# A change to a kernel

A Trainium2 kernel in Tile. Each change is traced through the code before it is run; then its result is given, and at the end why.

## The inputs

From the reference program:

~~~python
D_MODEL = 1024
BATCH = 1
SEQ = 2048
DEPTH = 1
N_META = 16
D_SSD = D_MODEL
SSD_HEAD_DIM = 64
SSD_HEADS = D_SSD // SSD_HEAD_DIM
SSD_GROUPS = 4
SSD_STATE = 128
SSD_CONV_K = 4
SSD_CHUNK = 128
SSD_CONV_DIM = D_SSD + 2 * SSD_GROUPS * SSD_STATE
GLA_HEADS = 4
GLA_DK = D_MODEL // 2
GLA_DV = D_MODEL
GLA_HEAD_K = GLA_DK // GLA_HEADS
GLA_HEAD_V = GLA_DV // GLA_HEADS
GLA_GATE_RANK = 16
GLA_GATE_TEMP = 16.0
GLA_CHUNK = 64
N_BRANCH = 2
D_BRANCH = D_MODEL
IN_WIDTHS = (
    D_SSD,
    SSD_CONV_DIM,
    SSD_HEADS,
    GLA_DK,
    GLA_DK,
    GLA_DV,
    GLA_DV,
    GLA_GATE_RANK,
    N_BRANCH * D_MODEL,
)
N_IN = sum(IN_WIDTHS)
EPS = 1e-6
kernel_name = "hybrid_ssd_gla_gated_merge"
_drawn_inputs = setup_inputs
def setup_inputs(seed: int = 0) -> dict:
    key = jax.random.key(seed)
    ks = jax.random.split(key, 16)
    f32 = jnp.float32
    nrm = jax.random.normal
    x = nrm(ks[0], (BATCH, SEQ, D_MODEL), f32)
    meta_tokens = nrm(ks[1], (N_META, D_MODEL), f32)
    norm_w = 1.0 + 0.02 * nrm(ks[2], (DEPTH, D_MODEL), f32)
    w_in = nrm(ks[3], (DEPTH, D_MODEL, N_IN), f32) * D_MODEL ** -0.5
    conv_w = nrm(ks[4], (DEPTH, SSD_CONV_K, SSD_CONV_DIM), f32) * SSD_CONV_K ** -0.5
    conv_b = 0.02 * nrm(ks[5], (DEPTH, SSD_CONV_DIM), f32)
    dt_init = jnp.exp(jax.random.uniform(ks[6], (DEPTH, SSD_HEADS), f32,
                                         minval=math.log(1e-3), maxval=math.log(1e-1)))
    dt_bias = dt_init + jnp.log(-jnp.expm1(-dt_init))
    a_log = jnp.log(jax.random.uniform(ks[7], (DEPTH, SSD_HEADS), f32, minval=1.0, maxval=16.0))
    d_skip = 1.0 + 0.1 * nrm(ks[8], (DEPTH, SSD_HEADS), f32)
    ssd_norm_w = 1.0 + 0.02 * nrm(ks[9], (DEPTH, D_SSD), f32)
    gla_gate_w2 = nrm(ks[10], (DEPTH, GLA_GATE_RANK, GLA_DK), f32) * GLA_GATE_RANK ** -0.5
    gla_gate_b = 0.5 * nrm(ks[11], (DEPTH, GLA_DK), f32)
    gla_norm_w = 1.0 + 0.02 * nrm(ks[12], (DEPTH, GLA_HEAD_V), f32)
    w_branch = nrm(ks[13], (DEPTH, N_BRANCH, D_BRANCH, D_MODEL), f32) * D_BRANCH ** -0.5
    w_out = nrm(ks[14], (DEPTH, D_MODEL, D_MODEL), f32) * D_MODEL ** -0.5
    final_norm_w = 1.0 + 0.02 * nrm(ks[15], (D_MODEL,), f32)
    return {"x": x, "meta_tokens": meta_tokens, "norm_w": norm_w, "w_in": w_in,
            "conv_w": conv_w, "conv_b": conv_b, "dt_bias": dt_bias, "a_log": a_log,
            "d_skip": d_skip, "ssd_norm_w": ssd_norm_w, "gla_gate_w2": gla_gate_w2,
            "gla_gate_b": gla_gate_b, "gla_norm_w": gla_norm_w, "w_branch": w_branch,
            "w_out": w_out, "final_norm_w": final_norm_w}
def setup_inputs(seed=0):
    import zlib
    import numpy as np
    out = dict(_drawn_inputs(seed))
    spreads = {}
    factors = {'norm_w': 3.013,
     'conv_b': 19.448,
     'ssd_norm_w': 200.0,
     'gla_norm_w': 106.192,
     'final_norm_w': 23.433,
     'd_skip': 62.073}
    for name, (base, spread) in spreads.items():
        noise = np.random.default_rng([zlib.crc32(name.encode()), seed]).standard_normal(out[name].shape)
        drawn = base * np.exp(spread * noise) if base else spread * noise
        out[name] = __import__('jax').numpy.asarray(drawn.astype(out[name].dtype))
    for name, factor in factors.items():
        out[name] = (out[name] * factor).astype(out[name].dtype)
    return out
~~~

## The kernel

This version passes the check below. Parts that the changes do not touch are left out, as marked.

~~~python
from contextlib import ExitStack
import concourse.bass as bass
import concourse.tile as tile
from concourse import mybir
from concourse._compat import with_exitstack
F32 = mybir.dt.float32
F32R = mybir.dt.float32r
BF16 = mybir.dt.bfloat16
U8 = mybir.dt.uint8
AF = mybir.ActivationFunctionType
ALU = mybir.AluOpType
P = 128
D = 1024
KT = 8
META = 16
BLK = 512
NCH = BLK // P
SG = 4
GH = 4
NH = 16
EPS = 1e-6
NWR = 4
NSQ = 5
NT4 = 5
NACT = 8
NC1 = 6
LEVELS = (64, 32, 16, 8, 4, 2)
NMSK = len(LEVELS) + 1
QSCALE = 128.0 ** -0.5
ITEMP = 1.0 / 16.0
T_SSD = 0
T_GLA = 16
T_GATE = 32
@with_exitstack
def trunk_kernel(ctx: ExitStack, tc: tile.TileContext, xm, xmt, w_feat, w_tok, w_zm, w_br, w_o,
# ... lines 36 to 40 left out
    def mk(pool, shape, dt, tag, **kw):
        cnt[0] += 1
        return pool.tile(shape, dt, tag=tag, name=f"{tag}_{cnt[0]}", **kw)
    base = ctx.enter_context(tc.tile_pool(name="base", bufs=1))
    wdram = ctx.enter_context(tc.tile_pool(name="wdram", bufs=1, space=bass.MemoryType.DRAM))
    dpool = ctx.enter_context(tc.tile_pool(name="dpool", bufs=2, space=bass.MemoryType.DRAM))
    mhalf = base.tile([P, 4], F32, name="mhalf")
    nc.vector.memset(mhalf, -0.5)
    def left(name):
        return wdram.tile([P, BLK], F32, tag=name, name=name, bufs=1)
    u_left = [[left(f"u_{b}_{kt}") for kt in range(KT)] for b in range(nblk)]
    y_left = [[[left(f"y{n}_{b}_{kt}") for kt in range(KT)] for b in range(nblk)] for n in range(2)]
    HB = BLK // 2
    UNIT = 2 * BLK
    nsb = seq // UNIT
    def make_sums(pool, tag, nb, braw, sums, j, c, store):
# ... lines 57 to 62 left out
        for o, x, y in ((b11, b12, b11), (b12, b22, b12), (b22, b22, b11), (b21, b21, b22)):
            nc.gpsimd.tensor_tensor(o, x, y, op=ALU.subtract)
        if store is None:
            for dst, src in zip(sums, pair):
                late_store(dst[j][:, :, cs], src, 2)
# ... lines 68 to 73 left out
    def late_store(dst, src, lag=1):
        stores.setdefault(step_no[0] + lag, []).append((dst, src))
    def new_sums(name):
        return [[wdram.tile([P, 2, BLK], F32, tag=f"{name}_t{i}_{j}", name=f"{name}_t{i}_{j}", bufs=1)
                 for j in range(4)] for i in range(2)]
    def braw_u(s):
        return lambda k, t: u_left[2 * s + t][k]
    def braw_y(n, s):
        return lambda k, t: y_left[n][2 * s + t][k]
    def braw_o(k, t):
        return w_o[t, :, k * BLK:(k + 1) * BLK]
# ... lines 85 to 98 left out
    upool = first.enter_context(tc.tile_pool(name="upool", bufs=2))
    wpool = first.enter_context(tc.tile_pool(name="wpool", bufs=3))
    bpool = first.enter_context(tc.tile_pool(name="bpool", bufs=1))
    wk = first.enter_context(tc.tile_pool(name="wk", bufs=2))
    sm = first.enter_context(tc.tile_pool(name="sm", bufs=4))
    const = first.enter_context(tc.tile_pool(name="const", bufs=1))
    pj = first.enter_context(tc.tile_pool(name="pj", bufs=3, space=bass.MemoryType.PSUM))
    pt = first.enter_context(tc.tile_pool(name="pt", bufs=3, space=bass.MemoryType.PSUM))
    pc = first.enter_context(tc.tile_pool(name="pc", bufs=2, space=bass.MemoryType.PSUM))
    def bank(pool, tag):
        return mk(pool, [P, 512], F32, tag)
    cst = const.tile([P, 4, P], F32, name="cst")
    ident = cst[:, 0, :]
    tri = cst[:, 1, :]
    tris = cst[:, 2:4, :]
    pv = const.tile([P, 118], F32, name="pv")
# ... lines 115 to 121 left out
    ones_r = const.tile([P, P], F32R, name="ones_r")
    ones = ones_r.bitcast(F32)
    ones_t = mk(wk, [P, P], F32, "bt")
    nc.vector.memset(ones_t, 1.0)
    nc.scalar.activation(ones_r, ones_t, AF.Copy)
    s_ssd = const.tile([P, SG, 256], F32, name="s_ssd")
    s_gla = const.tile([P, GH, 256], F32, name="s_gla")
    tails = const.tile([P, 16, 3], F32, name="tails")
    nc.vector.memset(tails, 0.0)
    kept, unsaved = {}, []
    def load_w(key, src):
# ... lines 133 to 136 left out
        else:
# ... lines 138 to 140 left out
            if u_stores and len(kept) > 2:
                nc.sync.dma_start(*u_stores.pop(0))
            nc.scalar.activation(hl[:, 0], raw, AF.Copy)
            nc.gpsimd.tensor_tensor(hl[:, 1], raw, hl[:, 0].bitcast(F32), op=ALU.subtract)
            kept[key] = wdram.tile([P, 2, n], F32, tag="k_" + key, name="k_" + key, bufs=1)
            unsaved.append((kept[key], hl.bitcast(F32)))
        return hl[:, 0], hl[:, 1]
    def save(n):
        while len(unsaved) > n:
            nc.sync.dma_start(*unsaved.pop(0))
    def accum(ps, stat, mov, first, last, **kw):
        (sh, sl), (mh, ml) = stat, mov
        nc.tensor.matmul(ps, sh, mh, start=first, stop=False, **kw)
        nc.tensor.matmul(ps, sh, ml, start=False, stop=False, **kw)
        nc.tensor.matmul(ps, sl, mh, start=False, stop=last, **kw)
    def proj_feat(key, src, segs, moving):
        pss = [bank(pj, "pj") for _ in segs]
        for half in range(2):
            h, lo = load_w(f"{key}_{half}", src[:, half * 512:(half + 1) * 512])
            for k4 in range(4):
                kt = half * 4 + k4
                cs = slice(k4 * P, (k4 + 1) * P)
                for ps, (a, n) in zip(pss, segs):
                    accum(ps[:, :n], (h[:, cs], lo[:, cs]), moving(kt, a, n), kt == 0, kt == KT - 1)
        return pss
    def proj_tok(key, src, u, starts, banks, width=256, per=2, sub=None):
        nq = KT // per
        opened = set()
        for q0 in range(0, nq, 2):
# ... lines 170 to 172 left out
            for i, ((bk, ps), a) in enumerate(zip(banks, starts)):
                c0 = sub if sub is not None and i >= NCH else 0
                for k2 in range(2 * per):
                    kt = q0 * per + k2
                    h, lo = ws[k2 // per]
                    cs = slice(k2 % per * width + c0, (k2 % per + 1) * width)
                    accum(ps[:, c0:width], tuple(t[:, kt, a:a + P] for t in u),
                          (h[:, cs], lo[:, cs]), bk not in opened, kt == KT - 1, skip_group_check=True)
                    opened.add(bk)
    def halves_of(pool, tag):
        bks = [bank(pool, tag) for _ in range(2)]
        return bks, [(i // 2, bks[i // 2][:, i % 2 * 256:(i % 2 + 1) * 256]) for i in range(4)]
    def rstd_of(ssq, n, scale):
        r = mk(sm, [P, 4], F32, "rstd")
        nc.vector.tensor_scalar(r[:, :n], ssq, scale, EPS, op0=ALU.mult, op1=ALU.add)
        nc.gpsimd.tensor_tensor(r[:, :n], r[:, :n], mhalf[:, :n], op=ALU.pow)
        return r
    def split(h, lo, src):
        nc.scalar.activation(h, src, AF.Copy)
        nc.vector.tensor_tensor(lo, src, h.bitcast(F32), op=ALU.subtract)
    u_stores = []
    def u_pair(tt):
        pair = mk(upool, [P, 2, KT * (META + BLK)], F32R, "u")[:, :, :KT * tt]
        return [pair[:, i].rearrange("p (k t) -> p k t", k=KT) for i in range(2)]
    def scale_u(kt, xk, rbc):
        nc.vector.scalar_tensor_tensor(xk, xk, norm_w[:, kt:kt + 1], rbc, op0=ALU.mult, op1=ALU.mult)
    def to_u(b, kt, xk, uh, ul):
        m0 = 0 if b else META
        nc.scalar.activation(uh[:, kt, :m0 + BLK], xk, AF.Copy)
        if b:
            nc.scalar.dma_start(u_left[b][kt], xk[:, m0:])
        else:
            u_stores.append((u_left[b][kt], xk[:, m0:]))
        nc.vector.tensor_tensor(ul[:, kt, :m0 + BLK], xk, uh[:, kt, :m0 + BLK].bitcast(F32), op=ALU.subtract)
    def first_u():
        tt = META + BLK
# ... lines 209 to 217 left out
        for kt in range(KT):
            nc.scalar.activation(sq[kt // 2][:, kt % 2], xs[kt], AF.Square)
            if kt:
                nc.vector.tensor_tensor(total, total, sq[kt // 2][:, kt % 2], op=ALU.add)
        at = [META + c * P for c in range(NCH)] + [0]
        n = len(at)
        ps = bank(pt, "pt")
        for i, a in enumerate(at):
            nc.tensor.matmul(ps[:, 2 * i:2 * i + 2], total[:, a:a + P], ones[:, :2], start=True, stop=True)
        r = mk(sm, [P, n], F32, "rs5", bufs=1)
        nc.vector.tensor_scalar(r, ps[:, :2 * n].rearrange("p (i two) -> p i two", two=2)[:, :, 0], 1.0 / D, EPS,
                                op0=ALU.mult, op1=ALU.add)
        nc.gpsimd.tensor_tensor(r, r, mhalf[:, 0:1].to_broadcast([P, n]), op=ALU.pow)
        rb, rm = bank(pt, "pt"), bank(pt, "pt")
        for c in range(NCH):
            nc.tensor.matmul(rb[:, c * P:(c + 1) * P], r[:, c:c + 1].to_broadcast([P, P]), ident,
                             start=True, stop=True)
        nc.tensor.matmul(rm[:, :META], r[:META, NCH:].to_broadcast([META, P]), ident[:META, :META],
                         start=True, stop=True)
        rbc = mk(wk, [P, 3 + META + BLK], F32, "cin")[:, :tt]
        nc.scalar.activation(rbc[:, :META], rm[:, :META], AF.Copy)
        nc.scalar.activation(rbc[:, META:], rb, AF.Copy)
        scale_u(0, xs[0], rbc)
        for kt in range(KT):
# ... lines 242 to 245 left out
    def load_u(b):
        row0 = META + b * BLK
        uh, ul = u_pair(BLK)
        def rows_rstd(r0, n):
            ss = mk(sm, [P, 1], F32, "ss")
            s2 = mk(sm, [P, 2], F32, "ss2")
            for i in range(2):
                xt = mk(wk, [P, META + BLK], F32, "acc")[:, :BLK]
                nc.sync.dma_start(xt, xm[r0:r0 + n, i * BLK:(i + 1) * BLK])
                nc.scalar.activation(xt, xt, AF.Square, accum_out=s2[:, i:i + 1])
            nc.vector.tensor_tensor(ss, s2[:, 0:1], s2[:, 1:2], op=ALU.add)
            r = mk(sm, [P, 1], F32, "rs1")
            nc.vector.tensor_scalar(r[:n], ss[:n], 1.0 / D, EPS, op0=ALU.mult, op1=ALU.add)
            nc.gpsimd.tensor_tensor(r[:n], r[:n], mhalf[:n, 0:1], op=ALU.pow)
            return r
# ... lines 261 to 265 left out
        for c in range(NCH):
            nc.tensor.matmul(rb[:, c * P:(c + 1) * P], rs[c].to_broadcast([P, P]), ident, start=True, stop=True)
        rbc = mk(wk, [P, 3 + META + BLK], F32, "cin")[:, :BLK]
        nc.scalar.activation(rbc, rb, AF.Copy)
        yield
        for kt in range(KT):
# ... lines 272 to 274 left out
            to_u(b, kt, xk, uh, ul)
            yield
        return uh, ul
    next_u = {}
    def fetch_u(b):
        next_u[b] = yield from load_u(b)
    with tc.manual_schedule(engines={mybir.EngineType.Activation, mybir.EngineType.DVE}):
        next_u[0] = first_u()
    nc.sync.dma_start(cst[:, 2:], cf32[:, 2:])
    hv = const.tile([P, 2, NH], F32, name="hv")
    nc.sync.dma_start(hv, hvec)
    hcw = const.tile([P, 16, 4], F32, name="hcw")
    nc.vector.tensor_scalar(hcw, conv_w, 0.5, None, op0=ALU.mult)
    hcb = const.tile([P, 16], F32, name="hcb")
    nc.vector.tensor_scalar(hcb, conv_b, 0.5, None, op0=ALU.mult)
    hsw = const.tile([P, 8], F32, name="hsw")
    nc.vector.tensor_scalar(hsw, ssd_w, 0.5, None, op0=ALU.mult)
    hgw = const.tile([P, 2], F32, name="hgw")
    nc.vector.tensor_scalar(hgw, gla_w, 0.5, None, op0=ALU.mult)
    nega = const.tile([P, NH], F32, name="nega")
    nc.scalar.activation(nega, hv[:, 1], AF.Exp)
    nc.vector.tensor_scalar(nega, nega, -1.0, None, op0=ALU.mult)
    w2r = mk(wk, [P, META + BLK], F32, "acc")[:48, :512]
    for i in range(3):
        nc.sync.dma_start(w2r[16 * i:16 * i + 16, :], gw2)
    w2 = const.tile([48, 512], F32R, name="w2")
    nc.scalar.activation(w2, w2r, AF.Copy)
    nc.vector.tensor_tensor(w2[32:48], w2r[32:48], w2[32:48].bitcast(F32), op=ALU.subtract)
    msk = const.tile([P, NMSK, P], U8, name="msk")
    mstg = mk(wk, [P, D], F32, "tok4", bufs=NT4)[:, :NMSK * P]
    nc.sync.dma_start(mstg, cmsk)
    nc.vector.tensor_copy(msk.rearrange("p l t -> p (l t)"), mstg)
    class Block:
        pass
    def new_block(b, u):
        o = Block()
        o.b, o.u = b, u
        o.m0 = META if b == 0 else 0
        o.tt = o.m0 + BLK
        o.segs_all = [(0, o.tt // 2), (o.tt // 2, o.tt // 2)] if b == 0 else [(0, BLK)]
        o.segs_real = [(o.m0, BLK)]
        o.starts = [o.m0 + c * P for c in range(NCH)]
        o.chunks = ([(0, META)] if o.m0 else []) + [(a, P) for a in o.starts]
        o.ci0 = 1 if o.m0 else 0
        o.nck = len(o.chunks)
        for nm in ("tkd", "tkc", "wde", "ecu", "dec"):
            setattr(o, nm, mk(bpool, [P, 5, NH], F32, nm, bufs=1))
        o.cumd = mk(dpool, [NH, BLK], F32, "cumd")
        o.g_all = mk(bpool, [P, GH, META + BLK], F32, "g_all")
        o.alr = mk(bpool, [P, 5, 48], F32, "alr")
        o.mov = lambda kt, a, n: tuple(t[:, kt, a:a + n] for t in u)
        return o
    def dt_chain(o, psd):
        m0, nck, ci0 = o.m0, o.nck, o.ci0
        tkd, tkc, wde, ecu, dec = o.tkd, o.tkc, o.wde, o.ecu, o.dec
        def t80(tag):
            return mk(sm, [P, 5, NH], F32, tag, bufs=1)[:, :nck]
        x = t80("dx")
        for i in range(nck):
            nc.vector.tensor_tensor(x[:, i], psd[i][:, 256:272], hv[:, 0], op=ALU.add)
            nc.scalar.activation(
                o.alr[:, i].rearrange("p (r c) -> p r c", c=16),
                psd[i][:, 272:288].unsqueeze(1).to_broadcast([P, 3, 16]), AF.Copy)
        e = t80("de")
        nc.scalar.activation(e, x, AF.Abs)
        nc.scalar.activation(e, e, AF.Exp, scale=-1.0)
        w1 = t80("dw")
        nc.vector.tensor_scalar(w1, e, 1.0, None, op0=ALU.add)
        ln = t80("dl")
        nc.scalar.activation(ln, w1, AF.Ln)
        nc.vector.scalar_tensor_tensor(e, w1, 1.0, e, op0=ALU.subtract, op1=ALU.subtract)
        nc.vector.tensor_tensor(ln, ln, e, op=ALU.subtract)
        dt = tkd[:, :nck]
        nc.vector.scalar_tensor_tensor(dt, x, 0.0, ln, op0=ALU.max, op1=ALU.add)
        nc.vector.tensor_tensor(x, dt, nega.unsqueeze(1).to_broadcast([P, nck, NH]), op=ALU.mult)
        yield
        ps = bank(pt, "pt")
        nc.tensor.matmul(ps[:, :nck * NH], tri, x.rearrange("p c h -> p (c h)"), start=True, stop=True)
        nc.vector.tensor_copy(tkc[:, :nck].rearrange("p c h -> p (c h)"), ps[:, :nck * NH])
        ps = bank(pt, "pt")
        if m0:
            nc.tensor.matmul(ps[:, :NH], ones[:META], x[:META, 0], start=True, stop=True)
        nc.tensor.matmul(ps[:, ci0 * NH:nck * NH], ones, x[:, ci0:].rearrange("p c h -> p (c h)"),
                         start=True, stop=True)
        psv = ps[:, :nck * NH].rearrange("p (c h) -> p c h", h=NH)
        nc.scalar.activation(dec[:, :nck], psv, AF.Exp)
        nc.vector.tensor_tensor(wde[:, :nck], psv, tkc[:, :nck], op=ALU.subtract)
        nc.vector.tensor_scalar(wde[:, :nck], wde[:, :nck], 0.0, None, op0=ALU.min)
        nc.scalar.activation(wde[:, :nck], wde[:, :nck], AF.Exp)
        nc.vector.tensor_tensor(wde[:, :nck], wde[:, :nck], dt, op=ALU.mult)
        nc.scalar.activation(ecu[:, :nck], tkc[:, :nck], AF.Exp)
        yield
        ps = bank(pt, "pt")
        for c in range(NCH):
            nc.tensor.transpose(ps[:NH, c * P:(c + 1) * P], tkc[:, ci0 + c], ident)
        cr = mk(wk, [P, 3 + META + BLK], F32, "cin")[:NH, :BLK]
        nc.scalar.activation(cr, ps[:NH], AF.Copy)
        nc.scalar.dma_start(o.cumd, cr)
    def gates(o):
        m0, tt, chunks, g_all = o.m0, o.tt, o.chunks, o.g_all
        ast = mk(wk, [P, META + BLK], F32R, "act", bufs=NACT)[:48, :tt]
        for a, n in ([(0, META), (m0, BLK)] if m0 else [(0, BLK)]):
            ps = bank(pt, "pt")
            for i, (ca, cn) in enumerate(chunks):
                if a <= ca < a + n:
                    nc.tensor.transpose(ps[:48, ca - a:ca - a + cn], o.alr[:cn, i], ident[:cn, :cn])
            nc.scalar.activation(ast[:, a:a + n], ps[:48, :n], AF.Copy)
            nc.vector.tensor_tensor(ast[:32, a:a + n], ps[:32, :n], ast[:32, a:a + n].bitcast(F32),
                                    op=ALU.subtract)
            nc.scalar.activation(ast[:16, a:a + n], ps[:16, :n], AF.Copy)
        yield
        for h2 in range(0, GH, 2):
            gmt = mk(wk, [P, 2, META + BLK], F32, "tok4", bufs=NT4)
            for h in (h2, h2 + 1):
                gm = gmt[:, h % 2, :tt]
                gb = gate_b[:, h:h + 1]
                for i, (a, n) in enumerate(o.segs_all):
                    ps = bank(*((pt, "pt") if i else (pj, "pj")))
                    nc.tensor.matmul(ps[:, :n], w2[:, h * P:(h + 1) * P], ast[:, a:a + n],
                                     start=True, stop=True)
                    nc.vector.tensor_scalar(gm[:, a:a + n], ps[:, :n], gb, 0.0, op0=ALU.add, op1=ALU.min)
                    nc.scalar.activation(g_all[:, h, a:a + n], ps[:, :n], AF.Abs, bias=gb)
            ga = g_all[:, h2:h2 + 2, :tt]
            nc.scalar.activation(ga, ga, AF.Exp, scale=-1.0)
            nc.scalar.activation(ga, ga, AF.Ln, bias=1.0)
            yield
            for h in (h2, h2 + 1):
                nc.vector.tensor_tensor(gmt[:, h % 2, :tt], gmt[:, h % 2, :tt], g_all[:, h, :tt], op=ALU.subtract)
                for a, n in chunks:
                    nc.vector.tensor_tensor_scan(g_all[:, h, a:a + n], ones[:, :n], gmt[:, h % 2, a:a + n], 0.0,
                                                 op0=ALU.mult, op1=ALU.add)
                yield
    def ssd_proj(o, g):
        m0, tt = o.m0, o.tt
        feats = []
        zs = mk(wk, [P, NCH, 256], F32, "tok4", bufs=NT4)
        if g == 0:
            pss = [bank(*pl) for pl in [(pj, "pj")] * 3 + [(pt, "pt")] + ([(pc, "pc")] if m0 else [])]
            yield from proj_tok("zm", w_zm, o.u, o.starts + [0] * o.ci0, list(enumerate(pss)), 288, 1, 256)
            begin(dt_chain(o, pss[NCH:] + pss[:NCH]))
            done = [(ps[:, :256], zs[:, c]) for c, ps in enumerate(pss[:NCH])]
        else:
            pss, places = halves_of(pj, "pj")
            yield from proj_tok(f"z{g}", w_tok[g], o.u, o.starts, places)
            done = [(ps, zs[:, 2 * r:2 * r + 2].rearrange("p c f -> p (c f)")) for r, ps in enumerate(pss)]
        for ps, dst in done:
            nc.scalar.activation(dst, ps, AF.Tanh, scale=0.5)
            nc.vector.scalar_tensor_tensor(dst, dst, 1.0, ps, op0=ALU.add, op1=ALU.mult)
        yield
        for j in range(4):
            ti = g * 4 + j
            pss = proj_feat(f"s{ti}", w_feat[T_SSD + ti], o.segs_all, o.mov)
            cin = mk(wk, [P, 3 + META + BLK], F32, "cin")
            acc = mk(wk, [P, META + BLK], F32, "acc")[:, :tt]
            nc.scalar.activation(cin[:, 0:3], tails[:, ti, :], AF.Copy)
            for ps, (a, n) in zip(pss, o.segs_all):
                nc.scalar.activation(cin[:, 3 + a:3 + a + n], ps[:, :n], AF.Copy)
                nc.scalar.activation(acc[:, a:a + n], ps[:, :n], AF.Identity, scale=hcw[:, ti, 3:4],
                                     bias=hcb[:, ti:ti + 1])
            nc.gpsimd.tensor_copy(tails[:, ti, :], cin[:, tt:tt + 3])
            for k in range(3):
                nc.vector.scalar_tensor_tensor(acc, cin[:, k:k + tt], hcw[:, ti, k:k + 1], acc,
                                               op0=ALU.mult, op1=ALU.add)
            f = mk(wk, [P, META + BLK], F32, "act", bufs=NACT)
            nc.scalar.activation(f[:, :tt], acc, AF.Tanh)
            nc.vector.scalar_tensor_tensor(f[:, :tt], f[:, :tt], 1.0, acc, op0=ALU.add, op1=ALU.mult)
            feats.append(f)
            yield
        begin(ssd_scan(o, g, feats, zs))
    cbs = {}
    def fetch_cb(o, g, c):
        cbs[g, c] = cb = mk(wk, [P, 4, P], F32, "cb", bufs=3)
        nc.scalar.dma_start(cb, o.cumd[4 * g:4 * g + 4, c * P:(c + 1) * P].unsqueeze(0).to_broadcast([P, 4, P]))
    def ssd_scan(o, g, feats, zs):
        m0, ci0 = o.m0, o.ci0
        tkd, tkc, wde, ecu, dec = o.tkd, o.tkc, o.wde, o.ecu, o.dec
        x0, x1, bf, cf = feats
        fetch_cb(o, g, 0)
        fetch_cb(o, g, 1)
        yield
        hs = slice(4 * g, 4 * g + 4)
        def hb(t, n):
            return t.unsqueeze(2).to_broadcast([n, 4, 64])
        if m0:
            ps = bank(pt, "pt")
            for j, f in enumerate((x0, x1, bf)):
                nc.tensor.transpose(ps[:META, j * P:(j + 1) * P], f[:, :META], ident)
            xw = mk(wk, [P, 4, 64], F32, "c1", bufs=NC1)
            nc.vector.tensor_tensor(xw[:META], ps[:META, :256].rearrange("p (a c) -> p a c", c=64),
                                    hb(wde[:META, 0, hs], META), op=ALU.mult)
            btm = mk(wk, [P, P], F32, "bt")
            nc.scalar.activation(btm[:META], ps[:META, 256:384], AF.Copy)
        def meta_state():
            ps = bank(pc, "pc")
            nc.tensor.matmul(ps[:, :256], btm[:META], xw[:META].rearrange("p a c -> p (a c)"),
                             start=True, stop=True)
            nc.vector.tensor_copy(s_ssd[:, g], ps[:, :256])
        sc = bank(pc, "pc")
        for c in range(NCH):
            a = m0 + c * P
            nc.tensor.matmul(sc[:, c * P:(c + 1) * P], bf[:, a:a + P], cf[:, a:a + P], start=True, stop=True)
        scm = mk(wk, [P, NCH, P], F32, "sq", bufs=NSQ)
        nc.vector.tensor_tensor(scm, sc.rearrange("p (c t) -> p c t", t=P),
                                tri.unsqueeze(1).to_broadcast([P, NCH, P]), op=ALU.mult)
        yt = mk(wk, [P, NCH, 256], F32, "tok4", bufs=NT4)
        ssq = mk(sm, [P, 4], F32, "ssq")
        held = {}
        def before(c):
            a = m0 + c * P
            ci = ci0 + c
            if c + 2 < NCH:
                fetch_cb(o, g, c + 2)
            cb = cbs.pop((g, c))
            ps = bank(pt, "pt")
            for j, f in enumerate((x0, x1, bf)):
                nc.tensor.transpose(ps[:, j * P:(j + 1) * P], f[:, a:a + P], ident)
            px = ps[:, :256].rearrange("p (h c) -> p h c", c=64)
            xdt = mk(wk, [P, 4, 64], F32, "c1", bufs=NC1)
            nc.vector.tensor_tensor(xdt, px, hb(tkd[:, ci, hs], P), op=ALU.mult)
            xw = mk(wk, [P, 4, 64], F32, "c1", bufs=NC1)
            nc.vector.tensor_tensor(xw, px, hb(wde[:, ci, hs], P), op=ALU.mult)
            nc.vector.tensor_tensor(yt[:, c].rearrange("p (h c) -> p h c", c=64), px,
                                    hb(d_skip[:, hs], P), op=ALU.mult)
            bt = mk(wk, [P, P], F32, "bt")
            nc.scalar.activation(bt, ps[:, 256:384], AF.Copy)
            dm = mk(wk, [P, 4, P], F32, "sq", bufs=NSQ)
            for h in range(4):
                nc.scalar.activation(dm[:, h], cb[:, h], AF.Relu, scale=-1.0,
                                     bias=tkc[:, ci, 4 * g + h:4 * g + h + 1])
            nc.scalar.activation(dm, dm, AF.Exp, scale=-1.0)
            nc.vector.tensor_tensor(dm, dm, scm[:, c].unsqueeze(1).to_broadcast([P, 4, P]), op=ALU.mult)
            held[c] = xdt, xw, bt, dm
        def after(c):
            a = m0 + c * P
            ci = ci0 + c
            xdt, xw, bt, dm = held.pop(c)
            py = bank(pc, "pc")
            for h in range(4):
                nc.tensor.matmul(py[:, h * 64:(h + 1) * 64], dm[:, h], xdt[:, h], start=True, stop=True)
            nc.tensor.matmul(py[:, 256:512], cf[:, a:a + P], s_ssd[:, g], start=True, stop=True)
            pst = bank(pc, "pc")
            nc.tensor.matmul(pst[:, :256], bt, xw.rearrange("p a c -> p (a c)"), start=True, stop=True)
            sv = s_ssd[:, g].rearrange("p (h c) -> p h c", c=64)
            nc.gpsimd.tensor_tensor(sv, sv, hb(dec[:, ci, hs], P), op=ALU.mult)
            nc.vector.tensor_tensor(s_ssd[:, g], s_ssd[:, g], pst[:, :256], op=ALU.add)
            yo = mk(wk, [P, 4, 64], F32, "c1", bufs=NC1)
            nc.vector.tensor_tensor(yo, py[:, 256:512].rearrange("p (h c) -> p h c", c=64),
                                    hb(ecu[:, ci, hs], P), op=ALU.mult)
            yof = yo.rearrange("p a c -> p (a c)")
            nc.vector.tensor_tensor(yof, yof, py[:, 0:256], op=ALU.add)
            nc.vector.tensor_tensor(yof, yof, yt[:, c], op=ALU.add)
            nc.vector.tensor_tensor(yt[:, c], yof, zs[:, c], op=ALU.mult)
            jk = mk(wk, [P, 256], BF16, "junk", bufs=1)
            nc.scalar.activation(jk, yt[:, c], AF.Square, accum_out=ssq[:, c:c + 1])
        before(0)
        yield
        if m0:
            meta_state()
            yield
        for c in range(1, NCH):
            before(c)
            after(c - 1)
            yield
        after(NCH - 1)
        yield
        r = rstd_of(ssq, 4, 1.0 / 1024)
        for c in range(NCH):
            nc.scalar.activation(yt[:, c], yt[:, c], AF.Identity, scale=r[:, c:c + 1])
        yield
        for j in range(2):
            ps = bank(pt, "pt")
            for c in range(NCH):
                nc.tensor.transpose(ps[:, c * P:(c + 1) * P], yt[:, c, j * P:(j + 1) * P], ident)
            yo = mk(wk, [P, BLK], F32, "gg", bufs=4)
            nc.scalar.activation(yo, ps, AF.Identity, scale=hsw[:, 2 * g + j:2 * g + j + 1])
            nc.scalar.dma_start(y_left[0][o.b][2 * g + j], yo)
    def gla_keys(o, h):
        t0 = T_GLA + 4 * h
        qs = mk(wk, [P, META + BLK], F32, "act", bufs=NACT)
        ps, = proj_feat(f"g{t0}", w_feat[t0], o.segs_real, o.mov)
        nc.scalar.activation(qs[:, :BLK], ps, AF.Copy, scale=QSCALE)
        yield
        kf = mk(wk, [P, META + BLK], F32, "act", bufs=NACT)
        for ps, (a, n) in zip(proj_feat(f"g{t0 + 1}", w_feat[t0 + 1], o.segs_all, o.mov), o.segs_all):
            nc.scalar.activation(kf[:, a:a + n], ps[:, :n], AF.Copy)
        return qs, kf
    def gla_values(o, h):
        m0 = o.m0
        vh = mk(wk, [P, NCH, 256], F32R, "tok4", bufs=NT4)
        vl = mk(wk, [P, NCH, 256], F32R, "tok4", bufs=NT4)
        vm = None
        pss, places = halves_of(pj, "pj")
        if m0:
            vm = mk(wk, [P, 256], F32, "c1", bufs=NC1)[:META]
            pv5 = bank(pt, "pt")
            places.append((2, pv5[:, :256]))
        yield from proj_tok(f"v{h}", w_tok[SG + h], o.u, o.starts + [0] * o.ci0, places)
        if m0:
            nc.scalar.activation(vm, pv5[:META, :256], AF.Copy)
        for r, ps in enumerate(pss):
            split(*[t[:, 2 * r:2 * r + 2].rearrange("p c f -> p (c f)") for t in (vh, vl)], ps)
        return (vh, vl), vm
    def gla_gates(o, h, gs):
        t0 = T_GLA + 4 * h
        for j in range(2):
            ps, = proj_feat(f"g{t0 + 2 + j}", w_feat[t0 + 2 + j], o.segs_real, o.mov)
            gg = mk(wk, [P, BLK], F32, "gg", bufs=4)
            nc.scalar.activation(gg, ps, AF.Tanh, scale=0.5)
            nc.vector.scalar_tensor_tensor(gg, gg, 1.0, ps, op0=ALU.add, op1=ALU.mult)
            gs.append(gg)
            yield
# ... lines 586 to 608 left out
    def gla_scan(o, h, qs, kf, got):
# ... lines 610 to 616 left out
        gl = mk(sm, [P, NCH + 1], F32, "gl")
        nc.scalar.activation(gl[:, :NCH], grc[:, :, P - 1], AF.Copy, scale=ITEMP)
        if m0:
            nc.scalar.activation(gl[:, NCH:], gf[:, META - 1:META], AF.Copy, scale=ITEMP)
            nc.scalar.activation(kd[:, :META], gf[:, :META], AF.Exp, scale=-ITEMP, bias=gl[:, NCH:])
        for c in range(NCH):
            cs = slice(m0 + c * P, m0 + (c + 1) * P)
            nc.scalar.activation(kd[:, cs], gf[:, cs], AF.Exp, scale=-ITEMP, bias=gl[:, c:c + 1])
        nc.vector.tensor_tensor(kd[:, :tt], kd[:, :tt], kf[:, :tt], op=ALU.mult)
        egl = mk(sm, [P, NCH], F32, "egl")
        nc.scalar.activation(egl, gl[:, :NCH], AF.Exp)
        qg = mk(wk, [P, META + BLK], F32, "act", bufs=NACT)[:, :BLK]
        nc.scalar.activation(qg, gr, AF.Exp, scale=ITEMP)
        nc.vector.tensor_tensor(qg, qg, q, op=ALU.mult)
        xa = mk(wk, [P, 2, P], F32, "c1", bufs=NC1)
        kqs = {}
        def level_in(half):
            nb = BLK // (2 * half)
            npc = P // (2 * half)
            def view(t):
                return t.rearrange("p (b two h) -> p b two h", two=2, h=half)
            def view5(t):
                return t.rearrange("p (r o b two h) -> p r o b two h", o=2, b=npc, two=2, h=half)
# ... lines 640 to 642 left out
            nc.vector.tensor_tensor(
                ex.rearrange("p (b s) -> p b s", s=2 * half), gr.rearrange("p (b s) -> p b s", s=2 * half),
                view(gr)[:, :, 0, half - 1:half].to_broadcast([P, nb, 2 * half]), op=ALU.subtract)
            nc.scalar.activation(ev[:, :, 0], ev[:, :, 0], AF.Exp, scale=-ITEMP)
            nc.scalar.activation(ev[:, :, 1], ev[:, :, 1], AF.Exp, scale=ITEMP)
            nc.vector.tensor_tensor(view(kq)[:, :, 0], ev[:, :, 0], view(k)[:, :, 0], op=ALU.mult)
            for i in range(2):
# ... lines 650 to 652 left out
        def level_out(half):
            kq = kqs.pop(half)
            ps = bank(pc, "pc")
            for r in range(2):
                nc.tensor.matmul(ps[:, r * P:(r + 1) * P], kq[:, 2 * r * P:(2 * r + 1) * P],
                                 kq[:, (2 * r + 1) * P:(2 * r + 2) * P], start=True, stop=True)
            pv2 = ps[:, :256].rearrange("p (r t) -> p r t", t=P)
            if half == 64:
                nc.scalar.activation(xa, pv2, AF.Copy)
            else:
                mi = msk[:, LEVELS.index(half)].unsqueeze(1).to_broadcast([P, 2, P])
                nc.vector.copy_predicated(xa, mi, pv2)
        level_in(64)
        yield
        if m0:
            ps = bank(pt, "pt")
            nc.tensor.transpose(ps[:META, :P], kd[:, :META], ident)
            btm = mk(wk, [P, P], F32, "bt")
            nc.scalar.activation(btm[:META], ps[:META, :P], AF.Copy)
        ps = bank(pt, "pt")
        for c in range(NCH):
            nc.tensor.transpose(ps[:, c * P:(c + 1) * P], kd[:, m0 + c * P:m0 + (c + 1) * P], ident)
        kdt = [mk(wk, [P, NCH, P], F32R, "kdt", bufs=2) for _ in range(2)]
        split(*[t.rearrange("p c t -> p (c t)") for t in kdt], ps)
# ... lines 677 to 680 left out
        if m0:
            ps = bank(pc, "pc")
            nc.tensor.matmul(ps[:, :256], btm[:META], got["v"][1], start=True, stop=True)
            nc.vector.tensor_copy(s_gla[:, h], ps[:, :256])
        level_out(32)
# ... lines 686 to 692 left out
        def halves(t):
            return t.rearrange("p (r o b two) -> p r o b two", o=2, b=P // 2, two=2)
        pn = mk(wk, [P, 2, P // 2, 2], F32, "c1", bufs=NC1)
        for i in range(2):
            eo = pn[:, :, :, 1 - i]
            nc.vector.tensor_tensor(eo, halves(gr)[:, :, i, :, 1], halves(gr)[:, :, i, :, 0], op=ALU.subtract)
        nc.scalar.activation(pn, pn, AF.Exp, scale=ITEMP)
        for i in range(2):
            eo = pn[:, :, :, 1 - i]
# ... lines 702 to 713 left out
        for hl, n in parts:
            ps = bank(pt, "pt")
            for i in range(2):
                nc.tensor.matmul(ps[:, :n], ones_r, hl[i], start=i == 0, stop=i == 1)
            sums_.append(ps)
        nc.vector.copy_predicated(xa, msk[:, len(LEVELS)].unsqueeze(1).to_broadcast([P, 2, P]),
                                  sums_[0][:, :256].rearrange("p (r t) -> p r t", t=P))
        att = mk(wk, [P, NCH, P], F32, "sq", bufs=NSQ)
        nc.vector.tensor_tensor(att.rearrange("p (r o) t -> p r o t", o=2),
                                xa.unsqueeze(2).to_broadcast([P, 2, 2, P]),
                                tris.unsqueeze(1).to_broadcast([P, 2, 2, P]), op=ALU.mult)
        nc.vector.copy_predicated(att, msk[:, 0].unsqueeze(1).to_broadcast([P, NCH, P]),
                                  sums_[1].rearrange("p (c t) -> p c t", t=P))
        atp = [mk(wk, [P, NCH, P], F32R, "atp", bufs=2) for _ in range(2)]
        split(*[t[:, 0::2] for t in atp], att[:, 0::2])
        yield
        ps = bank(pt, "pt")
        for r in range(2):
            nc.tensor.transpose(ps[:, r * P:(r + 1) * P], att[:, 2 * r + 1], ident)
        split(*[t[:, 1::2] for t in atp], ps[:, :256].rearrange("p (c t) -> p c t", t=P))
        yield
        ot = mk(wk, [P, NCH, 256], F32, "ot", bufs=1)
        ssq = mk(sm, [P, 4], F32, "ssq")
        for c in range(NCH):
# ... lines 738 to 740 left out
            accum(po[:, :256], [t[:, c] for t in atp], vc, True, False)
            nc.tensor.matmul(po[:, :256], qg[:, c * P:(c + 1) * P], s_gla[:, h], start=False, stop=True)
            nc.vector.scalar_tensor_tensor(s_gla[:, h], s_gla[:, h], egl[:, c:c + 1], po[:, 256:],
                                           op0=ALU.mult, op1=ALU.add)
            nc.scalar.activation(ot[:, c], po[:, :256], AF.Copy)
            jk = mk(wk, [P, 256], BF16, "junk", bufs=1)
            nc.scalar.activation(jk, po[:, :256], AF.Square, accum_out=ssq[:, c:c + 1])
# ... lines 748 to 750 left out
        for c in range(NCH):
            nc.scalar.activation(ot[:, c], ot[:, c], AF.Identity, scale=r[:, c:c + 1])
        yield
        gs = got["gs"]
        for j in range(2):
            ps = bank(pt, "pt")
            for c in range(NCH):
                nc.tensor.transpose(ps[:, c * P:(c + 1) * P], ot[:, c, j * P:(j + 1) * P], ident)
            nc.vector.scalar_tensor_tensor(gs[j], ps, hgw[:, j:j + 1], gs[j], op0=ALU.mult, op1=ALU.mult)
        yield
# ... lines 761 to 763 left out
    def begin(gen):
        begun.append(gen)
    def step():
        running.extend(begun)
        begun.clear()
        for gen in list(running):
            if next(gen, running) is running:
                running.remove(gen)
    def beside_unit(key):
        for j in range(4):
            for c in range(2):
                yield from make_sums(wpool, "wr", NWR, *sums[key], j, c, nc.sync)
# ... lines 776 to 792 left out
    def pool2(name, bufs, **kw):
        return second.enter_context(tc.tile_pool(name=name, bufs=bufs, reuse_waits="tile", **kw))
# ... lines 795 to 804 left out
    m_left = [[wdram.tile([P, 4, BLK], F32, tag=f"m_{b}_{j}", name=f"m_{b}_{j}", bufs=1) for j in range(2)]
              for b in range(nblk)]
    USES = {2: (0, 0), 5: (1, 1), 4: (1, 0), 3: (0, 1)}
    store = late_store
    def store_due(i):
        for k in sorted(k for k in stores if k <= i):
            for dst, src in stores.pop(k):
                nc.scalar.dma_start(dst, src)
    class Stage:
        def __init__(self, name, key, npairs, araw, use, fetch=None, ahead=0):
            self.name, self.npairs, self.araw, self.use = name, npairs, araw, use
            self.fetch, self.ahead = fetch, ahead
            self.braw, self.sums = sums[key]
            self.b, self.braws, self.a, self.ps, self.snap = {}, {}, {}, {}, {}
        def load_b(self, p, j):
            src = {1: lambda j: self.braw(j, 0), 2: lambda j: self.braw(4 + j, 0), 3: lambda j: self.braw(4 + j, 1),
                   4: lambda j: self.sums[1][j][:, 1], 5: lambda j: self.sums[0][j][:, 1],
                   6: lambda j: self.sums[1][j][:, 0], 7: lambda j: self.sums[0][j][:, 0]}[p]
            raw = self.braws[p, j] = mk(rpl, [P, BLK], F32, "br", bufs=5)
            nc.sync.dma_start(raw, src(j))
        def prep_b(self, p, j):
            raw = self.braws[p, j]
            t = mk(bpl, [P, 2, BLK], F32R, f"b{p}")
            nc.scalar.activation(t[:, 0], raw, AF.Copy)
            nc.vector.tensor_tensor(t[:, 1], raw, t[:, 0].bitcast(F32), op=ALU.subtract)
            self.b[p, j] = t
        def load_a(self, n):
            def raw(i, j):
                t = mk(rpl, [P, 4, P], F32, "ar", bufs=8)
                nc.sync.dma_start(t, self.araw(n, i, j))
                return t
# ... lines 836 to 839 left out
            s1, s2, s4 = [mk(rpl, [P, 4, P], F32, "as", bufs=6) for _ in range(3)]
            nc.gpsimd.tensor_tensor(s1, a21, a22, op=ALU.add)
            nc.gpsimd.tensor_tensor(s2, s1, a11, op=ALU.subtract)
            nc.gpsimd.tensor_tensor(a21, a11, a21, op=ALU.subtract)
            nc.gpsimd.tensor_tensor(s4, a12, s2, op=ALU.subtract)
            self.a[n] = {1: a11, 2: a12, 3: s4, 4: a22, 5: s1, 6: s2, 7: a21}
        def prep_a(self, n, p):
            src = self.a[n][p]
            t = mk(apl, [P, 2, 4, P], F32R, "a")
            nc.scalar.activation(t[:, 0], src, AF.Copy)
            nc.vector.tensor_tensor(t[:, 1], src, t[:, 0].bitcast(F32), op=ALU.subtract)
            self.a[n][p] = t
        def product(self, n, p):
# ... lines 853 to 862 left out
            if p in (1, 6, 5):
                sn = mk(opl, [P, BLK], F32, "sn", bufs=6)
                nc.scalar.activation(sn, ps, AF.Copy)
                self.snap[n, p] = sn
            if p in USES:
                self.use(n, *USES[p], self.ps[n, "b"] if p == 5 else ps, self.snap.get((n, {2: 1, 5: 5, 4: 6}.get(p))))
    def io():
        return mk(opl, [P, BLK], F32, "io", bufs=8)
    def total(ps, snap):
        if snap is None:
            return ps
        nc.vector.tensor_tensor(snap, snap, ps, op=ALU.add)
        return snap
    def gate_stage(s):
        def use(n, i, t, ps, snap):
            x = total(ps, snap)
            th = io() if snap is None else snap
            nc.scalar.activation(th, x, AF.Tanh, scale=0.5)
            store(g_left[2 * s + t][2 * n + i], th)
        return Stage(f"gate{s}", ("g", s), 8,
                     lambda n, i, j: w_feat[T_GATE + 2 * n + i, :, j * BLK:(j + 1) * BLK].rearrange(
                         "p (k c) -> p k c", c=P), use)
    def branch_stage(s, nb):
        got = {}
        def fetch(n, i, t):
            d, b = 2 * n + i, 2 * s + t
            got[n, i, t] = tiles = [io() for _ in range(1 + nb)]
            nc.sync.dma_start(tiles[0], g_left[b][nb * 8 + d])
            if nb:
                nc.sync.dma_start(tiles[1], p_left[b][d])
        def use(n, i, t, ps, snap):
            d, b = 2 * n + i, 2 * s + t
            th, *part = got.pop((n, i, t))
            x = total(ps, snap)
            nc.vector.scalar_tensor_tensor(th, th, 1.0, x, op0=ALU.add, op1=ALU.mult)
            if nb == 0:
                store(p_left[b][d], th)
            else:
                nc.vector.tensor_tensor(part[0], part[0], th, op=ALU.add)
                store(m_left[b][d // 4][:, d % 4], part[0])
        return Stage(f"br{nb}{s}", ("b", nb, s), 4,
                     lambda n, i, j: w_br[nb * 8 + 2 * n + i, :, j * BLK:(j + 1) * BLK].rearrange(
                         "p (k c) -> p k c", c=P), use, fetch, 3 - nb)
    def out_stage():
        fns, res, ssq, done = [], {}, {}, set()
        def fetch(n, i, t):
            r0 = (2 * n + i) * P
            res[n, i, t] = r = io()
            nc.sync.dma_start(r, xm[META + r0:META + r0 + P, t * BLK:(t + 1) * BLK])
        def use(n, i, t, ps, snap):
            r0 = (2 * n + i) * P
            r = res[n, i, t]
            done.add((n, i, t))
            x = total(ps, snap)
            nc.vector.scalar_tensor_tensor(r, x, 0.5, r, op0=ALU.mult, op1=ALU.add)
            if (n, i) not in ssq:
                ssq[n, i] = mk(spl, [P, 2], F32, "ssf")
            jk = mk(spl, [P, BLK], BF16, "junk", bufs=1)
            nc.scalar.activation(jk, r, AF.Square, accum_out=ssq[n, i][:, t:t + 1])
            if (n, i, 1 - t) in done:
                while len(fns) < 2:
                    fns.append(mk(rpl, [P, BLK], F32, "br", bufs=5))
                    nc.sync.dma_start(fns[-1], fnw[:, (len(fns) - 1) * BLK:len(fns) * BLK].to_broadcast([P, BLK]))
                q = ssq[n, i]
                nc.vector.tensor_tensor(q[:, 0:1], q[:, 0:1], q[:, 1:2], op=ALU.add)
# ... lines 928 to 940 left out
    PS = (1, 2, 6, 7, 5, 3, 4)
# ... lines 942 to 946 left out
    AHEAD, LOAD = 5, 7.5
    todo = {}
    def at(pos, fn):
        pos = max(pos, -1)
        todo.setdefault(int(pos // 1), []).append((pos, len(todo), fn))
# ... lines 952 to 972 left out
    def run(i):
        for _, _, fn in sorted(todo.get(i, []), key=lambda e: e[0]):
            fn()
# ... lines 976 to 989 left out
    def tiles(w, width):
        n = w.shape[1] // width
        t = w.reshape(KT, P, n, width).transpose(2, 1, 0, 3)
        return np.ascontiguousarray(t.reshape(n, P, KT * width))
    o_z, o_xs, o_b, o_c, o_dt = 0, 1024, 2048, 2560, 3072
    o_q, o_k, o_v, o_g, o_a, o_m = 3088, 3600, 4112, 5136, 6160, 6176
    def cols(o, n):
        return w_in[:, o:o + n]
# ... lines 998 to 1021 left out
    def pcol(v):
        return v.reshape(-1, P).T
    cw = np.asarray(inputs["conv_w"])[0]
    cb = np.asarray(inputs["conv_b"])[0]
# ... lines 1026 to 1040 left out
def kernel(**inputs):
# ... lines 1042 to 1046 left out
    for name, a in _layout(inputs).items():
        a = _np.ascontiguousarray(a)
        arrays[f"in_{name}"] = a
        args.append(nc.dram_tensor(f"in_{name}", a.shape, mybir.dt.from_np(a.dtype), kind="ExternalInput").ap())
    shape = inputs["x"].shape
    args.append(nc.dram_tensor("out_h", shape[1:], F32, kind="ExternalOutput").ap())
# ... lines 1053 to 1057 left out
~~~

## The check

Each version is built for the chip and then run in the instruction-level simulator with its race detector on. The run must end, and the outputs must be finite and agree with the reference within bounds. A version can fail by a data race, a semaphore race, a deadlock, NaN or inf, wrong values, a read of memory that it has not written, or a refusal by the build. The simulator fills memory that was never written with NaN and refuses most reads of bytes that still belong to an earlier tile. Tile gives a tile its slot at its first write; tiles of one tag take their slots in the order in which the code first writes them, while other ready work may be reordered; a deadlock over slots is found when the kernel is built. The race detector takes semaphore waits and drains, with what follows from them, as order. Queue order serves between TensorE's matmuls and transposes, except in the row-tile case below; on another engine it does not order a compute instruction's write after an earlier compute instruction's read, whatever the distance. It also counts as data races, when nothing orders them, two engines on one PSUM bank and 32-partition quadrant, reads included; two matmuls from different row tiles of one tiling mode into one bank and quadrant; and two Pool instructions in which different Q7 cores both read or both write the same 16 partitions, the cores being counted from each operand's start partition. A wait on an engine's compute instruction covers its earlier compute instructions. Most reads of SBUF or PSUM bytes last written under another tensor's name are refused, padding included.

## Change 1, to the kernel above

~~~diff
--- before.py
+++ after.py
@@ -317,7 +317,7 @@
         o.chunks = ([(0, META)] if o.m0 else []) + [(a, P) for a in o.starts]
         o.ci0 = 1 if o.m0 else 0
         o.nck = len(o.chunks)
-        for nm in ("tkd", "tkc", "wde", "ecu", "dec"):
+        for nm in ("tkd", "ntc", "wde", "ecu", "dec"):
             setattr(o, nm, mk(bpool, [P, 5, NH], F32, nm, bufs=1))
         o.cumd = mk(dpool, [NH, BLK], F32, "cumd")
         o.g_all = mk(bpool, [P, GH, META + BLK], F32, "g_all")
@@ -326,7 +326,7 @@
         return o
     def dt_chain(o, psd):
         m0, nck, ci0 = o.m0, o.nck, o.ci0
-        tkd, tkc, wde, ecu, dec = o.tkd, o.tkc, o.wde, o.ecu, o.dec
+        tkd, ntc, wde, ecu, dec = o.tkd, o.ntc, o.wde, o.ecu, o.dec
         def t80(tag):
             return mk(sm, [P, 5, NH], F32, tag, bufs=1)[:, :nck]
         x = t80("dx")
@@ -350,7 +350,8 @@
         yield
         ps = bank(pt, "pt")
         nc.tensor.matmul(ps[:, :nck * NH], tri, x.rearrange("p c h -> p (c h)"), start=True, stop=True)
-        nc.vector.tensor_copy(tkc[:, :nck].rearrange("p c h -> p (c h)"), ps[:, :nck * NH])
+        nc.vector.tensor_scalar(ntc[:, :nck].rearrange("p c h -> p (c h)"), ps[:, :nck * NH], -1.0, None,
+                                op0=ALU.mult)
         ps = bank(pt, "pt")
         if m0:
             nc.tensor.matmul(ps[:, :NH], ones[:META], x[:META, 0], start=True, stop=True)
@@ -358,17 +359,17 @@
                          start=True, stop=True)
         psv = ps[:, :nck * NH].rearrange("p (c h) -> p c h", h=NH)
         nc.scalar.activation(dec[:, :nck], psv, AF.Exp)
-        nc.vector.tensor_tensor(wde[:, :nck], psv, tkc[:, :nck], op=ALU.subtract)
+        nc.vector.tensor_tensor(wde[:, :nck], psv, ntc[:, :nck], op=ALU.add)
         nc.vector.tensor_scalar(wde[:, :nck], wde[:, :nck], 0.0, None, op0=ALU.min)
         nc.scalar.activation(wde[:, :nck], wde[:, :nck], AF.Exp)
         nc.vector.tensor_tensor(wde[:, :nck], wde[:, :nck], dt, op=ALU.mult)
-        nc.scalar.activation(ecu[:, :nck], tkc[:, :nck], AF.Exp)
+        nc.scalar.activation(ecu[:, :nck], ntc[:, :nck], AF.Exp, scale=-1.0)
         yield
         ps = bank(pt, "pt")
         for c in range(NCH):
-            nc.tensor.transpose(ps[:NH, c * P:(c + 1) * P], tkc[:, ci0 + c], ident)
+            nc.tensor.transpose(ps[:NH, c * P:(c + 1) * P], ntc[:, ci0 + c], ident)
         cr = mk(wk, [P, 3 + META + BLK], F32, "cin")[:NH, :BLK]
-        nc.scalar.activation(cr, ps[:NH], AF.Copy)
+        nc.scalar.activation(cr, ps[:NH], AF.Copy, scale=-1.0)
         nc.scalar.dma_start(o.cumd, cr)
     def gates(o):
         m0, tt, chunks, g_all = o.m0, o.tt, o.chunks, o.g_all
@@ -447,7 +448,7 @@
         nc.scalar.dma_start(cb, o.cumd[4 * g:4 * g + 4, c * P:(c + 1) * P].unsqueeze(0).to_broadcast([P, 4, P]))
     def ssd_scan(o, g, feats, zs):
         m0, ci0 = o.m0, o.ci0
-        tkd, tkc, wde, ecu, dec = o.tkd, o.tkc, o.wde, o.ecu, o.dec
+        tkd, ntc, wde, ecu, dec = o.tkd, o.ntc, o.wde, o.ecu, o.dec
         x0, x1, bf, cf = feats
         fetch_cb(o, g, 0)
         fetch_cb(o, g, 1)
@@ -499,10 +500,9 @@
             nc.scalar.activation(bt, ps[:, 256:384], AF.Copy)
             dm = mk(wk, [P, 4, P], F32, "sq", bufs=NSQ)
             for h in range(4):
-                nc.scalar.activation(dm[:, h], cb[:, h], AF.Relu, scale=-1.0,
-                                     bias=tkc[:, ci, 4 * g + h:4 * g + h + 1])
-            nc.scalar.activation(dm, dm, AF.Exp, scale=-1.0)
-            nc.vector.tensor_tensor(dm, dm, scm[:, c].unsqueeze(1).to_broadcast([P, 4, P]), op=ALU.mult)
+                nc.scalar.activation(dm[:, h], cb[:, h], AF.Exp, bias=ntc[:, ci, 4 * g + h:4 * g + h + 1])
+            nc.vector.scalar_tensor_tensor(dm, dm, 1.0, scm[:, c].unsqueeze(1).to_broadcast([P, 4, P]),
+                                           op0=ALU.min, op1=ALU.mult)
             held[c] = xdt, xw, bt, dm
         def after(c):
             a = m0 + c * P
~~~

### Trace

1. Hunks in the diff's order.
 - `new_block`: tile name, tag and attribute `tkc` become `ntc`. Still `[P, 5, NH]` F32, `bufs=1`, in `bpool`.
 - `dt_chain` head: the unpacking follows the rename.
 - Cumulative sum: a PSUM-to-SBUF `tensor_copy` becomes a VectorE `tensor_scalar` by -1.0, so `ntc` holds the negated sum.
 - `wde`: `psv - tkc` becomes `psv + ntc`. `ecu`: Exp gains `scale=-1.0`.
 - Transpose: input is `ntc`; the Copy into `cr` gains `scale=-1.0`. DRAM tile `cumd` keeps its shape.
 - `ssd_scan` head: rename.
 - `before(c)`: Relu with bias `tkc`, then Exp over the whole `dm`, then a multiply, become four Exps with bias `ntc` and one `scalar_tensor_tensor` (min 1.0, mult by `scm`). Tag `sq`, `bufs=NSQ` unchanged.

2. Does any reader still use the old name? The printed readers are `dt_chain` and `ssd_scan`, and both unpack `o.ntc`. `gates` uses `alr` and `g_all`. `gla_scan` is printed in part, and its printed lines name neither. The loop's `setattr` creates `o.ntc` before `begin(dt_chain(...))`. No stale printed use is found.

3. Is `ntc` fully written before it is read? Block 0 has nck = 5, so 5·16 = 80 columns are written from `ps[:, :80]` on 128 partitions. A later block has nck = 4, with 64 columns. `before(c)` reads ci = ci0 + c: 1..4 in block 0 and 0..3 later. The last bias column is 4·3 + 3 = 15 of ci 4 in block 0, inside the 80. `ssd_scan` yields before it reads, and group 0's scan begins after four feature tiles, while `dt_chain` needs only its yields. The order of the data itself is Tile's semaphore work on the same tile.

4. Is the new `tensor_scalar` legal? One PSUM input, F32 SBUF output, immediate scalar, on VectorE: the Trainium skill's PSUM page allows that read, with at most one PSUM tensor input. The new `wde` add has `psv` as its only PSUM input and `ntc` in SBUF. It reads bank `ps` on VectorE while `dec`'s Exp reads it on ScalarE, a pair present before; Tile serialises same-bank accesses of two engines within a tensor.

5. Do the signs agree? With s the cumulative sum, `ntc = -s`. `psv + ntc = total - s`, as before. `ecu = Exp(-1·ntc) = Exp(s)`. The transpose gives -s and the Copy by -1 restores s in `cumd`. Negation is exact in fp32. `cb` therefore still holds s_t along the free dimension on every partition.

6. Is `dm` algebraically the same? Before: Relu(-s_t + s_p), then Exp of its negative, giving exp(min(s_t - s_p, 0)). After: min(exp(s_t - s_p), 1). These are equal in exact arithmetic. On the diagonal both parts are the same fp32 number, so the exponent is 0. At t > p it is negative, so the value is at most 1.

7. Slots for `dm`: the four Exps write `dm[:, 0]` to `dm[:, 3]`, 4·128 columns covering the whole tile, and the VectorE operation reads all of it in place. Each `cb[:, h]` is still read once. The removed ScalarE Exp had no other consumer. The new VectorE op takes an SBUF `dm` and an SBUF broadcast of `scm[:, c]`, shapes `[P, 4, P]` on both sides, starting at partition 0. Operand rules close. Tags and order of first writes are unchanged: `cb`, `c1`, `bt`, `sq`.

8. How large does the exponent become where t < p? There s_t - s_p is positive, because `x = dt * nega` is negative at each token and s falls along the chunk. The previous form clamped before Exp; the new one clamps after. At c = 0, p = 127, t = 0 the exponent is the sum of dt·|A| over tokens 1..127.

9. Numbers for that sum. `norm_w` is scaled by 3.013, and `w_in` has spread 1/32 over 1024 inputs, so the dt projection has spread about 3. `dt_bias` is the inverse softplus of 0.001 to 0.1, thus about -6.9 to -2.25. For bias -2.25, the mean of softplus is near 0.5, so 127 tokens give about 60. For a middle bias of -4.6 the mean is near 0.15, giving about 19. |A| = exp(a_log) lies between 1 and 16 with mean 8.5. The middle head reaches about 160 and the largest may reach several hundred. Fp32 Exp overflows above about 88.7.

10. Is that confined to a rare head or chunk? With 16 heads and 16 chunks, many (p, t) pairs in the upper half of the wait-free range 0..127 exceed 88.7 for heads of middling A and dt. The middle trip, c = 2, and the last, c = 3, have the same statistics, as the sum restarts per chunk through `tri`. So `nc.scalar.activation(dm[:, h], cb[:, h], AF.Exp, bias=ntc[...])` writes +inf into `dm`.

11. Does the inf reach the result? `op0=ALU.min` with 1.0 makes it 1, and `scm` is 0 at t < p by the `tri` multiply, so the product is 0, not inf·0. The matmul input is finite, and by arithmetic alone the output would agree. But an infinity has been written by one instruction and read by the next, which is inf on the way. The line that would prevent it, the Relu before Exp, is gone.

12. Do other printed exponents produce inf in the passing code? `wde` keeps `op0=ALU.min` with 0 before its Exp; `ecu` and `dec` take nonpositive arguments; the softplus takes `-|x|`. The gate exponent uses Abs with scale -1. These Exps thus never overflow, so nothing there shows an infinite intermediate being tolerated.

13. Weighing: names, signs, slots, banks and operands close. The remaining event is the overflow of the masked half of `dm`, close to certain on these inputs and independent of the schedule. The forecast is inf on the way at the first scan's `dm`; the doubt is whether a transient infinity removed by the min is counted.

Verdict before the run: it produces NaN or inf (chance of passing: 36 in 100).

### Result

The version produced NaN or inf.

~~~text
NonfiniteError: dt.float32@cb_103_986_set:[[512, 128], [1, 128]]_acted has 5220 nonfinite elements, 31.8603515625%
~~~

## Trying a fix

Step 10 found this fault: the Exp over `cb[:, h]` overflows. The message shows it on a `cb` slice, 128 by 128 with row step 512 = 4·128; 5220 of 16384 elements are 31.86%. The repair must clamp `cb` plus `ntc` at 0 before Exp.

~~~diff
--- before.py
+++ after.py
@@ -501,5 +501,7 @@
             dm = mk(wk, [P, 4, P], F32, "sq", bufs=NSQ)
             for h in range(4):
-                nc.scalar.activation(dm[:, h], cb[:, h], AF.Exp, bias=ntc[:, ci, 4 * g + h:4 * g + h + 1])
+                nc.vector.tensor_scalar(dm[:, h], cb[:, h], ntc[:, ci, 4 * g + h:4 * g + h + 1], 0.0,
+                                        op0=ALU.add, op1=ALU.min)
+            nc.scalar.activation(dm, dm, AF.Exp)
             nc.vector.scalar_tensor_tensor(dm, dm, 1.0, scm[:, c].unsqueeze(1).to_broadcast([P, 4, P]),
                                            op0=ALU.min, op1=ALU.mult)
~~~

Every argument of Exp is now at most 0, so `dm` stays finite, and the unmasked half keeps its values. `gates` already uses a column scalar with add, then min 0.0. The four writes cover all 512 columns of `dm`. The new risk is that VectorE now writes `dm` first and reads `cb`, which moves the slot waits of `sq` and `cb`; their tile order is unchanged, so the pass is likely. Chance of passing: 90 in 100.

The patched version passed the check.

The pass confirms that the bounded argument clears the fault and that no other failure was hidden; the patched version was not run on a chip. It cures the overflow at its source but gives up the bias folded into four Exps. The `op0=ALU.min` with 1.0 stays as a second bound. "The repair must clamp `cb` plus `ntc` at 0" is too strong: any bound from 0 to somewhat below 88.7 before Exp, with the later min kept, would also prevent the infinity and keep the values.

## Why change 1 failed

The deciding rule is that a ScalarE activation, here the Exp, may not give inf even if a later instruction removes it. It comes from the check as its result shows it. Before the change these lines were protected by `AF.Relu, scale=-1.0`, which bounded the argument ahead of the Exp.

On a chip, min(inf, 1) = 1 and the zero of `scm` would give 0, so likely only the checker objects. That is not run.

The trace in hindsight. Steps 8 to 11 decided it and hold: the clamp moved behind the Exp, the positive exponent at t < p, its size, and the infinity that the min hides. Recounted, 127 x 0.15 x 8.5 is about 162, as step 9's "about 160" says, and 127 x 0.5 is about 64 beside its "about 60". Those dt means are estimates; the failing run confirms an overflow for one head's slice only.

The result settles step 13's doubt: a transient infinity is counted. Counted through `mk`, the named `cb` tile, number 103, is the first that `fetch_cb` makes, so it belongs to "the first scan". Step 2 and step 12's survey of exponents cover printed lines only; parts of `gla_scan` and `level_in` are left out. The patched version's pass shows that the renaming and the signs of `ntc`, closed in steps 2 and 5, agree with the reference within bounds.

To carry over. When a clamp on an exponent is moved behind the Exp, work out the largest unclamped argument over the masked half too. The checker counts an infinity in the Exp's own result, even where a later min and a zero mask would remove it.
